# A change to a kernel

A Trainium2 kernel in Tile for eight cores. Each change is traced through the code before it is run; then its result is given, and at the end why.

## The inputs

From the reference program:

~~~python
D_MODEL = 1024
BATCH = 1
SEQ = 512
DEPTH = 1
GRID_W = 64
HEAD_DIM = 64
ATTN_HEADS = 8
ATTN_KV_HEADS = 2
ATTN_GROUP = ATTN_HEADS // ATTN_KV_HEADS
ROPE_THETA = 10000.0
Q_BLOCK = 128
HGRN_HEADS = 8
HGRN_KEY_DIM = 64
HGRN_VAL_DIM = 64
HGRN_CHUNK = 32
ATTN_WIDTH = ATTN_HEADS * HEAD_DIM
KV_WIDTH = ATTN_KV_HEADS * HEAD_DIM
HGRN_KW = HGRN_HEADS * HGRN_KEY_DIM
HGRN_VW = HGRN_HEADS * HGRN_VAL_DIM
D_FF = 2816
NORM_EPS = 1e-6
IN_SPLITS = (ATTN_WIDTH, KV_WIDTH, KV_WIDTH, HGRN_KW, HGRN_KW, HGRN_KW, HGRN_VW, HGRN_VW, D_MODEL, D_MODEL)
IN_WIDTH = 3 * KV_WIDTH + ATTN_WIDTH - KV_WIDTH + 3 * HGRN_KW + 2 * HGRN_VW + 2 * D_MODEL
kernel_name = "hybrid_gqa_axial_hgrn2_macaron"
_drawn_inputs = setup_float32
def setup_float32(seed: int = 0) -> dict:
    key = jax.random.key(0)
    ks = jax.random.split(key, 20)
    f32 = jnp.float32
    def w(k, shape, fan_in):
        return jax.random.normal(k, shape, f32) * (fan_in ** -0.5)
    def gain(k, shape):
        return 1.0 + 0.02 * jax.random.normal(k, shape, f32)
    return {
        "x": jax.random.normal(ks[0], (BATCH, SEQ, D_MODEL), f32),
        "ffn1_norm_g": gain(ks[1], (DEPTH, D_MODEL)),
        "ffn1_w_gate": w(ks[2], (DEPTH, D_MODEL, D_FF), D_MODEL),
        "ffn1_w_up": w(ks[3], (DEPTH, D_MODEL, D_FF), D_MODEL),
        "ffn1_w_down": w(ks[4], (DEPTH, D_FF, D_MODEL), D_FF),
        "mix_norm_g": gain(ks[5], (DEPTH, D_MODEL)),
        "w_in": w(ks[6], (DEPTH, D_MODEL, IN_WIDTH), D_MODEL),
        "q_norm_g": gain(ks[7], (DEPTH, HEAD_DIM)),
        "k_norm_g": gain(ks[8], (DEPTH, HEAD_DIM)),
        "hgrn_lb_logits": 0.1 * jax.random.normal(ks[9], (2, DEPTH + 1, HGRN_KW), f32),
        "hgrn_out_norm_g": gain(ks[10], (DEPTH, HGRN_VW)),
        "w_branch_attn": w(ks[11], (DEPTH, ATTN_WIDTH, D_MODEL), ATTN_WIDTH),
        "w_branch_hgrn": w(ks[12], (DEPTH, HGRN_VW, D_MODEL), HGRN_VW),
        "w_out": w(ks[13], (DEPTH, D_MODEL, D_MODEL), D_MODEL),
        "ffn2_norm_g": gain(ks[14], (DEPTH, D_MODEL)),
        "ffn2_w_gate": w(ks[15], (DEPTH, D_MODEL, D_FF), D_MODEL),
        "ffn2_w_up": w(ks[16], (DEPTH, D_MODEL, D_FF), D_MODEL),
        "ffn2_w_down": w(ks[17], (DEPTH, D_FF, D_MODEL), D_FF),
        "final_norm_g": gain(ks[18], (D_MODEL,)),
    }
def setup_float32(seed=0):
    import zlib
    import numpy as np
    out = dict(_drawn_inputs(seed))
    spreads = {}
    factors = {'ffn1_norm_g': 5.869,
     'mix_norm_g': 5.759,
     'q_norm_g': 8.0,
     'k_norm_g': 8.0,
     'hgrn_lb_logits': 8.0,
     'hgrn_out_norm_g': 8.0,
     'ffn2_norm_g': 7.548,
     'final_norm_g': 2.91}
    for name, (base, spread) in spreads.items():
        noise = np.random.default_rng([zlib.crc32(name.encode()), seed]).standard_normal(out[name].shape)
        drawn = base * np.exp(spread * noise) if base else spread * noise
        out[name] = __import__('jax').numpy.asarray(drawn.astype(out[name].dtype))
    for name, factor in factors.items():
        out[name] = (out[name] * factor).astype(out[name].dtype)
    return out
def setup_inputs():
    return {k: jnp.asarray(v).astype(jnp.bfloat16) for k, v in setup_float32(0).items()}
~~~

## The kernel

This version passes the check below. Parts that the changes do not touch are left out, as marked.

~~~python
import numpy as np
import ml_dtypes
import concourse.bass as bass
from concourse import mybir
from concourse.libnrt import PhysicalAddress, logical_to_physical_core_id, get_dma_mask_from_physical
BF = mybir.dt.bfloat16
F16 = mybir.dt.float16
F32 = mybir.dt.float32
AF = mybir.ActivationFunctionType
OP = mybir.AluOpType
AX = mybir.AxisListType
EPS = 1e-6
def input_shard_spec():
    w4 = ("core_b", "hbm")
    return {
        "x": (None, "core_a", None),
        "ffn1_w_gate": (None, None, w4), "ffn1_w_up": (None, None, w4), "ffn1_w_down": (None, w4, None),
        "ffn2_w_gate": (None, None, w4), "ffn2_w_up": (None, None, w4), "ffn2_w_down": (None, w4, None),
        "w_branch_attn": (None, None, "hbm"), "w_branch_hgrn": (None, None, "hbm"),
        "w_out": (None, "hbm", None),
        "hgrn_lb_logits": (None, None, "hbm"), "hgrn_out_norm_g": (None, "hbm"),
    }
def peer(arm, lg):
    base = arm.logical - arm.logical % 8
    ph = logical_to_physical_core_id(base + lg, arm.node_id_4)
    pa = PhysicalAddress.from_phys(ph, arm.node_id_4)
    return pa, get_dma_mask_from_physical(arm.pa.phys, ph)
def count(arm, lg):
    base = arm.logical - arm.logical % 8
    ph = logical_to_physical_core_id(base + lg, arm.node_id_4)
    return bin(get_dma_mask_from_physical(ph, arm.pa.phys)).count("1")
# ... lines 32 to 49 left out
def rope_consts():
    pos = np.arange(512, dtype=np.float32)
    inv = (np.float32(10000.0) ** (-np.arange(16, dtype=np.float32) / 16)).astype(np.float32)
    ang = np.concatenate([np.floor(pos / 64)[:, None] * inv, (pos % 64)[:, None] * inv], axis=1)
    return np.concatenate([np.cos(ang), np.sin(ang)], axis=1).astype(np.float32)
def kernel(tc, ins, outs):
    nc = tc.nc
    V, A, T, G, SP = nc.vector, nc.scalar, nc.tensor, nc.gpsimd, nc.sync
# ... lines 58 to 63 left out
    d_pair = nc.inline_tensor((np.tile(eye[:32, :32], (4, 4))).astype(np.float32), name="c_pair")
    d_rope = nc.inline_tensor(rope_consts(), name="c_rope")
    SYNC = mybir.DependencyInfo(mybir.DependencyClass.Sync, mybir.DependencyReason.DATA)
    with tc.sbuf_pool(name="w", bufs=1) as wp, tc.psum_pool(name="ps", bufs=5) as pp:
        def sb(shape, dt, name, tag=None):
            return wp.tile(shape, dt, name=name, tag=tag or name)
        def bank(name, dt=F32, hold=False):
            return pp.tile([128, 512] if dt == F32 else [128, 1024], dt, name=name, tag="hold" if hold else "bank", bufs=4)
        gates = {}
        def load(out, in_, gate=None):
            d = SP.dma_start(out=out, in_=in_)
            if gate is not None:
                gates.setdefault(gate, []).append(d)
            return d
        def mark(gate, inst):
            for d in gates.pop(gate, ()):
                tc.add_manual_dep(d.ins, inst.ins.name, SYNC, reason="load window " + gate)
        gv = ins["ffn1_w_gate"][0].rearrange("(k p) n -> p k n", p=128)
        uv = ins["ffn1_w_up"][0].rearrange("(k p) n -> p k n", p=128)
        gu1 = sb([128, 2, 8, 704], BF, "gu1", tag="w0")
        d1 = sb([128, 6, 1024], BF, "d1", tag="w2")
        ident = sb([128, 128], BF, "ident")
        gain_r = [sb([8, 128], BF, f"gain_r{i}") for i in range(3)]
        xin = sb([128, 2, 1024], BF, "xin", tag="b4")
        SP.dma_start(out=xin[:], in_=ins["x"][0].rearrange("(j p) c -> p j c", p=128))
        SP.dma_start(out=ident[:], in_=d_id[:, :])
        SP.dma_start(out=gu1[:, 0, :, 0:256], in_=gv[:, :, 0:256])
        for i, nm in enumerate(["ffn1_norm_g", "mix_norm_g", "ffn2_norm_g"]):
            A.dma_start(out=gain_r[i][:], in_=ins[nm][0].rearrange("(k p) -> k p", p=128))
        SP.dma_start(out=gu1[:, 1, :, 0:256], in_=uv[:, :, 0:256])
        for k in range(0, 8, 4):
            SP.dma_start(out=gu1[:, 0, k:k + 4, 256:704], in_=gv[:, k:k + 4, 256:704])
        for k in range(0, 8, 4):
            SP.dma_start(out=gu1[:, 1, k:k + 4, 256:704], in_=uv[:, k:k + 4, 256:704])
        dd = ins["ffn1_w_down"][0]
        SP.dma_start(out=d1[:, 0:5, 0:512], in_=dd[0:640, 0:512].rearrange("(k p) n -> p k n", p=128))
        SP.dma_start(out=d1[0:64, 5, :], in_=dd[640:704, :])
        SP.dma_start(out=d1[:, 0:5, 512:1024], in_=dd[0:640, 512:1024].rearrange("(k p) n -> p k n", p=128))
        pid = SP.partition_id()
        hh = pid % 2
        bb = (pid // 2) % 2
        rr = pid // 2
        xown = sb([128, 1024], BF, "xown", tag="j2")
        SP.dma_start(out=xown[:], in_=ins["x"][0][bass.ds(bb * 128, 128), :])
        wsec = {}
        for nm, o, w in (("A", 0, 512), ("B", 512, 384), ("C", 896, 512), ("D", 1408, 256), ("E", 1664, 512), ("F", 2176, 512)):
            wsec[nm] = (sb([128, 8, w], BF, "win" + nm), o, w)
        def wslice(o, w):
            for t_, o_, w_ in wsec.values():
                if o_ <= o < o_ + w_:
                    return t_[:, :, o - o_:o - o_ + w]
        wv = ins["w_in"][0].rearrange("(k p) n -> p k n", p=128)
        def load_in(dst, off, width, gate=None, part=None):
            lo, n = part or (0, width)
            load(wslice(dst, width)[:, :, lo:lo + n], wv[:, :, bass.ds(hh * width + off + lo, n)], gate)
        load_in(0, 1280, 256)
        load_in(256, 1792, 256)
        cosin = sb([128, 64], F32, "cosin")
        load(cosin[:], d_rope[bass.ds(rr * 128, 128), :])
        qg = sb([128, 2, 64], BF, "qg")
        load(qg[:, 0, :], ins["k_norm_g"][0].partition_broadcast(128))
        load(qg[:, 1, :], ins["q_norm_g"][0].partition_broadcast(128))
        lbl = sb([128, 2, 2, 256], BF, "lbl")
        load(lbl[:], ins["hgrn_lb_logits"][:, :, :].partition_broadcast(128))
        ident16 = sb([128, 128], F16, "ident16")
        load(ident16[:], d_id16[:, :])
        load_in(512, 512, 64, "gA")
        load_in(576, 640, 64, "gA")
        load_in(640, 0, 256, "g0")
        load_in(896, 768, 256, "g1")
        hcs = sb([128, 2, 896], F16, "hcs", tag="hcsx")
        load(hcs[:], d_hc[:, :, :], "g1")
        load_in(1152, 2304, 256, "g1")
        msk = sb([128, 2, 128], BF, "msk")
        load(msk[:], d_hm[:, :, :], "g1")
        hng = sb([128, 256], BF, "hng")
        load(hng[:], ins["hgrn_out_norm_g"][0].partition_broadcast(128), "g1")
        load_in(1408, 2816, 256, "g1")
        load_in(1664, 3328, 512, "g1", (0, 256))
        load_in(1664, 3328, 512, "g1", (256, 256))
        load_in(2176, 4352, 512, "g2", (0, 256))
        load_in(2176, 4352, 512, "g2", (256, 256))
        wba = sb([128, 4, 512], BF, "wba")
        wbh = sb([128, 4, 512], BF, "wbh")
        for t_, nm in ((wba, "w_branch_attn"), (wbh, "w_branch_hgrn")):
            load(t_[:, 0:2, :], ins[nm][0][bass.ds(hh * 256, 256), :].rearrange("(k p) n -> p k n", p=128), "g3")
            load(t_[:, 2:4, :], ins[nm][0][bass.ds((1 - hh) * 256, 256), :].rearrange("(k p) n -> p k n", p=128), "g3")
        wo = sb([128, 4, 1024], BF, "wo")
        wov = ins["w_out"][0].rearrange("(k p) n -> p k n", p=128)
# ... lines 153 to 171 left out
        rb1 = [sb([128, 512], BF, f"rb1{n}") for n in range(2)]
# ... lines 173 to 176 left out
        r2 = [sb([128, 512], BF, f"r2{n}") for n in range(2)]
# ... lines 178 to 188 left out
        re2 = sb([128, 3], F32, "re2")
        for i_, f_ in enumerate((1.0, 4.0)):
            G.memset(rc2[:, i_:i_ + 1], f_ / 1024)
            G.memset(re2[:, i_:i_ + 1], f_ * EPS)
        G.memset(ones[:], 1.0)
        epsb = sb([128, 1], F32, "epsb")
        G.memset(epsb[:], EPS)
        V.memset(d1[64:128, 5, :], 0.0)
        G.memset(rs[:, :, :, :, 0:64], 0.0)
        G.memset(rs[:, :, :, :, 64:66], 1.0)
        G.memset(outb[0][:], 0.0)
        G.memset(outb[1][:], 0.0)
        def rstd_of(ss, n, scale, name, eng=None):
            o = sb([128, n], F32, name)
            (eng or G).tensor_scalar(out=o[:], in0=ss, scalar1=scale, scalar2=EPS, op0=OP.mult, op1=OP.add)
            G.tensor_tensor(out=o[:], in0=o[:], in1=nhalf[:, 0:n], op=OP.pow)
            return o
        def lrstd(ss, n, scale, name):
            o = sb([128, n], F32, name)
            A.activation(o[:], ss, AF.Ln, scale=scale, bias=epsb[:, 0:1])
            A.activation(o[:], o[:], AF.Exp, scale=-0.5)
            return o
        with tc.collective(replica_groups=[list(range(8))],
                           shared_outs=[ra1[0][:], ra1[1][:], rb1[0][:], rb1[1][:], kv[:], rs[:], oa[:], oh[:], r2[0][:], r2[1][:], hxo[:], ryo[:], x2r[:], r3[0][:], r3[1][:], outb[0][:], outb[1][:]], sems=22) as cc, \
                tc.manual_schedule(engines={mybir.EngineType.PE, mybir.EngineType.Activation, mybir.EngineType.DVE, mybir.EngineType.Pool}):
            sem = cc.sems
            POOL = [mybir.EngineType.Pool]
            LAG, NLOC = 3, 5
# ... lines 217 to 219 left out
            def switch(lag=LAG):
                idx = len(sent)
                sent.append({})
                lo, done[0] = done[0], max(done[0], idx - lag + 1)
                for arm in tc.SwitchCoreId(POOL, n=128):
                    key = (arm.logical, arm.pa.phys)
                    for i_ in range(lo, idx - lag + 1):
                        drain(arm, key, i_)
                    yield (arm, idx, key)
            def drain(arm, key, i):
                if i >= 0 and sent[i].get(key):
                    n_, srcs = sent[i][key]
                    cc.wait_inc(local[i % NLOC], n_, acquire_for_writing=srcs, block_collective=True)
            def send(ctx, lg, dst, src, s):
                arm, idx, key = ctx
                pa, mask = peer(arm, lg)
                cc.remote_dma(dst, src, remote_sem=s, pid=pa.pnc, routing_id=pa.rid, dma_engine_mask=mask, local_sem=local[idx % NLOC])
                n_, srcs = sent[idx].get(key, (0, []))
                sent[idx][key] = (n_ + bin(mask).count("1"), srcs + [src])
            def warm(n, name, hold=True):
                b_ = bank(name, hold=hold)
                return [T.matmul(b_[:], lhsT=wu[:, 0:128], rhs=wu[:], start=True, stop=True) for _ in range(n)][0]
# ... lines 242 to 246 left out
            xT = sb([128, 8, 2, 128], BF, "xT", tag="c4")
            px = [bank("pxa", BF), bank("pxb", BF)]
            for q_ in range(2):
                for j in range(2):
                    for k in range(4 * q_, 4 * q_ + 4):
                        o_ = 256 * (k % 4) + 128 * j
                        T.transpose(px[q_][:, o_:o_ + 128], xin[:, j, 128 * k:128 * k + 128], ident[:])
                if q_ == 0:
                    gp = bank("gp", BF)
                    gains = sb([128, 8], F32, "gains")
                    T.transpose(gp[:, 0:8], gain_r[0][:], ident[0:8, 0:8])
                    A.activation(gains[:], gp[:, 0:8], AF.Copy)
            for q_ in range(2):
                V.tensor_tensor(out=xT[:, 2 * q_:2 * q_ + 2].rearrange("p k j t -> p k (j t)"), in0=px[0][:, 512 * q_:512 * q_ + 512].rearrange("p (k t) -> p k t", k=2),
                                in1=gains[:, 2 * q_:2 * q_ + 2].unsqueeze(2).to_broadcast([128, 2, 256]), op=OP.mult)
            for k in range(4):
                A.activation(xT[:, 4 + k].rearrange("p j t -> p (j t)"), px[1][:, 256 * k:256 * k + 256], AF.Copy, scale=gains[:, 4 + k:5 + k])
            A.activation(junk[:], xin[:, 0, :], AF.Square, accum_out=ss1[:, 0:1])
            V.scalar_tensor_tensor(out=junk2[:], in0=xin[:, 1, :], scalar=1.0, in1=xin[:, 1, :], op0=OP.mult, op1=OP.mult, accum_out=ss1[:, 1:2])
            rs1 = rstd_of(ss1[:], 2, 1.0 / 1024, "rs1")
            dg = sb([128, 2, 128], F32, "dg")
            for j in range(2):
                V.tensor_scalar(out=dg[:, j, :], in0=ident[:], scalar1=rs1[:, j:j + 1], scalar2=None, op0=OP.mult)
            R = sb([128, 256], F32, "R")
            hTt = [sb([128, 2, n_, 128], BF, f"hT{i}") for i, n_ in enumerate((2, 2, 1, 1))]
            hT = [(hTt[0], 0), (hTt[0], 1), (hTt[1], 0), (hTt[1], 1), (hTt[2], 0), (hTt[3], 0)]
            V.memset(hTt[3][64:128], 0.0)
            sg = sb([128, 6, 256], BF, "sg", tag="a3")
            gs = sb([128, 6, 256], F32, "gs", tag="g6")
            for c in range(3):
                blks = [(2 * c, 128), (2 * c + 1, 128 if c < 2 else 64)]
                bg = bank(f"bg{c}")
                bu = bank(f"bu{c}")
                parts = [(128, 2 * c, 2)] if c < 2 else [(128, 4, 1), (64, 5, 1)]
                vw = lambda b_, mw, m, nb_: b_[0:mw, 256 * (m - 2 * c):256 * (m - 2 * c) + 256 * nb_].rearrange("p (a t) -> p a t", a=nb_)
                rbc = lambda mw, nb_: R[0:mw, :].unsqueeze(1).to_broadcast([mw, nb_, 256])
                for w_, b_ in ((0, bg), (1, bu)):
                    for i, (m, mw) in enumerate(blks):
                        for k in (0, 1, 4, 5, 2, 3, 6, 7):
                            o_ = 128 * m
                            T.matmul(b_[0:mw, 256 * i:256 * i + 256], lhsT=gu1[:, w_, k, o_:o_ + mw], rhs=xT[:, k].rearrange("p j t -> p (j t)"),
                                     start=(k == 0), stop=(k == 7))
                    if c == 0 and w_ == 1:
                        pR = bank("pR", hold=True)
                        T.matmul(pR[:, 0:256], lhsT=ones[:], rhs=dg[:].rearrange("p j t -> p (j t)"), start=True, stop=True)
                        V.tensor_copy(R[:], pR[:, 0:256])
                    for w2, (mw, m, nb_) in [(w2, p_) for w2 in (([], [0, 1])[w_] if c == 0 else [w_]) for p_ in parts]:
                        if w2 == 0:
                            V.tensor_tensor(out=gs[0:mw, m:m + nb_, :], in0=vw(bg, mw, m, nb_), in1=rbc(mw, nb_), op=OP.mult)
                            A.activation(sg[0:mw, m:m + nb_, :], gs[0:mw, m:m + nb_, :], AF.Silu)
                            V.tensor_tensor(out=gs[0:mw, m:m + nb_, :], in0=sg[0:mw, m:m + nb_, :], in1=rbc(mw, nb_), op=OP.mult)
                        else:
                            for j in range(2):
                                V.tensor_tensor(out=hT[m][0][0:mw, bass.ds(blk if j else 1 - blk, 1), :, :].rearrange("p o a t -> p (o a) t"),
                                                in0=vw(bu, mw, m, nb_)[:, :, 128 * j:128 * j + 128], in1=gs[0:mw, m:m + nb_, 128 * j:128 * j + 128], op=OP.mult)
            gp2 = bank("gp2", BF)
            gains2 = sb([128, 24], F32, "gains2")
            for i in (1, 2):
                T.transpose(gp2[:, 8 * i:8 * i + 8], gain_r[i][:], ident[0:8, 0:8])
            V.tensor_copy(gains2[:, 8:24], gp2[:, 8:24])
            ropeA = sb([128, 2, 64], F32, "ropeA")
            ropeB = sb([128, 2, 64], F32, "ropeB")
            nsin = sb([128, 32], F32, "nsin")
            lbd = sb([128, 2, 256], F32, "lbd")
            lbt = sb([128, 512], F32, "lbt")
            G.tensor_scalar(out=nsin[:], in0=cosin[:, 32:64], scalar1=-1.0, scalar2=None, op0=OP.mult)
            for i in range(2):
                for half in range(2):
# ... lines 315 to 319 left out
            for j in range(2):
                for c0, w in ((0, 512), (512, 512)) if j == 0 else ((0, 512), (512, 256), (768, 256)):
                    n = c0 // 512
                    bd = bank(f"bd{j}{c0}", hold=True)
                    for m in range(6):
                        mm = T.matmul(bd[:, 0:w], lhsT=hT[m][0][:, j, hT[m][1], :], rhs=d1[:, m, c0:c0 + w],
                                      start=(m == 0), stop=(j == 0 and m == 5))
                        if j == 0 and n == 1 and m == 3:
                            mark("gA", mm)
                        if j == 1 and n == 0 and m == 2:
                            mark("g0", mm)
                        if c0 == 768 and m == 5:
                            mark("g1", mm)
                    if j == 1:
                        T.matmul(bd[:, 0:w], lhsT=ident[:], rhs=ra1[n][:, c0 - 512 * n:c0 - 512 * n + w], start=False, stop=True)
                    sc_ = 1.0 if j == 0 else 0.5
                    A.activation(p1[:, j, c0:c0 + w], bd[:, 0:w], AF.Copy, scale=sc_)
                    for ctx in switch():
                        arm = ctx[0]
                        lg = arm.logical % 8
                        if j == 0:
                            s_ = sem[0 if n == 0 else 19]
                            send(ctx, lg ^ 2, ra1[n][:], p1[:, 0, c0:c0 + w], s_)
                            cc.wait_inc(s_, count(arm, lg ^ 2), acquire=[ra1[n][:]])
                        else:
                            s_ = sem[1 if n == 0 else 12]
                            send(ctx, lg ^ 1, rb1[n][:, c0 - 512 * n:c0 - 512 * n + w], p1[:, 1, c0:c0 + w], s_)
                            if c0 != 512:
                                cc.wait_inc(s_, (1 if n == 0 else 2) * count(arm, lg ^ 1), acquire=[rb1[n][:]])
                if j == 0:
                    A.activation(lbt[:], lbd[:].rearrange("p a b -> p (a b)"), AF.Tanh, scale=0.5)
                    V.tensor_scalar(out=lbt[:], in0=lbt[:], scalar1=-0.25, scalar2=-0.25, op0=OP.mult, op1=OP.add)
            def col(s_, o, w):
                return s_[o // 512][:, o % 512:o % 512 + w] if isinstance(s_, list) else s_[:, o:o + w]
            def hx_stage(bs, s_, first, last, qs=(0, 1)):
                for q_ in qs:
                    for k in range(4 * q_, 4 * q_ + 4):
                        mm = T.matmul(bs[q_][:, 128 * (k % 4):128 * (k % 4) + 128], lhsT=col(s_, 128 * k, 128), rhs=ident[:],
                                      start=(first and k % 4 == 0), stop=last, skip_group_check=True)
                return mm
            def bx_stage(bx, s_, first, last, qs=(0, 1)):
                for q_ in qs:
                    mm = T.matmul(bx[q_][:], lhsT=ident[:], rhs=col(s_, 512 * q_, 512), start=first, stop=last, skip_group_check=True)
                return mm
            def hx_evac(hx, bs, gcol, q_):
                V.tensor_tensor(out=hx[:, 4 * q_:4 * q_ + 4, :], in0=bs[q_][:].rearrange("p (k t) -> p k t", k=4),
                                in1=gains2[:, gcol + 4 * q_:gcol + 4 * q_ + 4].unsqueeze(2).to_broadcast([128, 4, 128]), op=OP.mult)
            def square(ss, src, q_):
                A.activation(junk[:, 512 * q_:512 * q_ + 512], src, AF.Square, accum_out=ss[:, q_:q_ + 1])
            def row_rstd(ss, name):
                rr_ = sb([128, 2], F32, name + "r")
                V.scalar_tensor_tensor(out=rr_[:], in0=ss[:, 0:1].to_broadcast([128, 2]), scalar=ss[:, 1:2], in1=rc2[:, 0:2], op0=OP.add, op1=OP.mult)
                V.tensor_tensor(out=rr_[:], in0=rr_[:], in1=re2[:, 0:2], op=OP.add)
                G.tensor_tensor(out=rr_[:], in0=rr_[:], in1=nhalf[:, 0:2], op=OP.pow)
                return rr_
            hx1 = sb([128, 8, 128], BF, "hx1")
            x1 = sb([128, 1024], BF, "hx1x")
            t1 = sb([128, 1024], F32, "t1", tag="g6")
            ss1x = sb([128, 2], F32, "hx1ss")
            bs1 = [bank("hx1a"), bank("hx1b")]
            hx_stage(bs1, xown, True, False)
            hx_stage(bs1, p1[:, 1, :], False, False)
            hx_stage(bs1, rb1, False, True)
            for q_ in range(2):
                c_ = slice(512 * q_, 512 * q_ + 512)
                V.tensor_tensor(out=t1[:, c_], in0=xown[:, c_], in1=p1[:, 1, c_], op=OP.add)
            for q_ in range(2):
                c_ = slice(512 * q_, 512 * q_ + 512)
                V.tensor_tensor(out=x1[:, c_], in0=t1[:, c_], in1=rb1[q_][:], op=OP.add)
            hx_evac(hx1, bs1, 8, 0)
            square(ss1x, x1[:, 0:512], 0)
            for k in range(4):
                A.activation(hx1[:, 4 + k, :], bs1[1][:, 128 * k:128 * k + 128], AF.Copy, scale=gains2[:, 12 + k:13 + k])
            square(ss1x, x1[:, 512:1024], 1)
            rx2 = row_rstd(ss1x, "hx1")
            rx, rxh = rx2[:, 0:1], rx2[:, 1:2]
            def proj(o, w, b_, lo=0):
                for k in range(8):
                    mm = T.matmul(b_[:, lo:lo + w], lhsT=hx1[:, k, :], rhs=wslice(o, w)[:, k, :], start=(k == 0), stop=(k == 7))
                return mm
            b1 = bank("pf")
            proj(0, 512, b1)
            b2 = bank("pa")
            proj(512, 384, b2)
            th = sb([128, 512], F32, "th", tag="thx")
            A.activation(th[:], b1[:], AF.Tanh, scale=rxh)
            A.preload_act_table_set("natural_log_exp_and_others")
            kf = sb([128, 512], F32, "kf")
# ... lines 408 to 431 left out
            def rope(E_, lo, n, tb):
                a_ = akq[:, lo:lo + n, :]
                if tb == 0:
                    E_.tensor_tensor(out=ra[:, lo:lo + n, :], in0=a_, in1=ropeA[:, tb, :].unsqueeze(1).to_broadcast([128, n, 64]), op=OP.mult)
                for half in range(2):
                    E_.tensor_tensor(out=rb[:, lo:lo + n, 32 * half:32 * half + 32], in0=akq[:, lo:lo + n, 32 - 32 * half:64 - 32 * half],
                                     in1=ropeB[:, tb, 32 * half:32 * half + 32].unsqueeze(1).to_broadcast([128, n, 32]), op=OP.mult)
# ... lines 439 to 479 left out
            def kmm(d, p):
                bk = bank(f"bk{d}{p}")
                mm = T.matmul(bk[:], lhsT=lf[:, 256 * d + 128 * p:256 * d + 128 * p + 128], rhs=hcs[:, d, 0:512], start=True, stop=True)
                A.activation(eK[:, d, p, :], bk[:], AF.Exp)
                return mm
# ... lines 485 to 527 left out
            P = sb([128, 4, 512], F16, "P", tag="a4")
            PT = sb([128, 4, 4, 128], F16, "PT", tag="b4")
# ... lines 530 to 537 left out
            def kq(d):
                for p in range(2):
                    V.tensor_tensor(out=kK[:, d, p], in0=eK[:, d, p, :].rearrange("q (n s) -> q n s", n=4),
                                    in1=qkT[:, 2 + 2 * d + p, :].unsqueeze(1).to_broadcast([128, 4, 128]), op=OP.mult)
                    (V if d == 0 else G).tensor_tensor(out=q12[:, d, p], in0=eQ[:, d, p, :].rearrange("q (a t) -> q a t", a=2),
                                    in1=qkT[:, p, :].unsqueeze(1).to_broadcast([128, 2, 128]), op=OP.mult)
            bsa = []
            def score(hd, hold=False):
                e, p = hd % 2, hd // 2
                b_ = bank(f"sa{hd}", hold=hold)
                bsa.append(b_)
                T.matmul(b_[:], lhsT=qT[64 * e:64 * e + 64, p, :], rhs=kv[64 * e:64 * e + 64, :, 0:128], start=True, stop=True)
            def maxof(hd):
                V.tensor_reduce(out=mx[:, hd:hd + 1], in_=bsa[hd][:], axis=AX.X, op=OP.max)
            def nbexp(pr):
                V.scalar_tensor_tensor(out=nb[:, 2 * pr:2 * pr + 2], in0=mx[:, 2 * pr:2 * pr + 2], scalar=-1.0, in1=qsc[:, 2 * pr:2 * pr + 2], op0=OP.mult, op1=OP.mult)
                for hd in range(2 * pr, 2 * pr + 2):
                    A.activation(P[:, hd, :], bsa[hd][:], AF.Exp, scale=qsc[:, hd:hd + 1], bias=nb[:, hd:hd + 1], accum_out=sums[:, hd:hd + 1])
            st = sb([128, 2, 2, 64], F32, "st")
            S = sb([128, 2, 2, 64], BF, "S")
            def dec(i):
                return rs[:, i, :, :, 64:65].to_broadcast([128, 2, 2, 64])
# ... lines 560 to 564 left out
            def smm(d):
                for p in range(2):
                    for n in range(4):
                        for e in range(2):
                            i = 2 * p + d
                            T.matmul(sc[e][:, 128 * i + 32 * n:128 * i + 32 * n + 32], lhsT=kK[64 * e:64 * e + 64, d, p, n, :],
                                     rhs=q12[64 * e:64 * e + 64, d, p, 0, 32 * n:32 * n + 32], start=True, stop=True)
# ... lines 572 to 593 left out
            def mask(e):
                V.scalar_tensor_tensor(out=sT[:, e].rearrange("q p d t -> q p (d t)"), in0=sc[e][:].rearrange("q (p x) -> q p x", p=2), scalar=1e30,
                                       in1=msk[:].rearrange("q d t -> q (d t)").unsqueeze(1).to_broadcast([128, 2, 256]), op0=OP.min, op1=OP.mult)
            def pt(pr):
                bt = bank(f"bt{pr}", F16)
                for i in range(8):
                    hd, j = 2 * pr + i // 4, i % 4
                    T.transpose(bt[:, 128 * i:128 * i + 128], P[:, hd, 128 * j:128 * j + 128], ident16[:])
                return bt
            mask(0)
            mask(1)
            bgb = bank("pgb", hold=True)
            def gbh(lo, hi):
                for k in range(lo, hi):
                    T.matmul(bgb[:], lhsT=hx1[:, k, :], rhs=wslice(2176, 512)[:, k, :], start=(k == 0), stop=(k == 7))
            bt0 = pt(0)
            for _ in range(3):
                T.matmul(bgb[:], lhsT=wu[:, 0:128], rhs=wu[:], start=True, stop=True)
            V.tensor_copy(PT[:, 0:2].rearrange("q a b c -> q (a b c)"), bt0[:])
            bh = [bank("bhe"), bank("bho")]
            for e in range(2):
                for p in range(2):
                    hd = 2 * p + e
                    o_ = bh[e][:, 64 * p:64 * p + 64]
                    for d in range(2):
                        T.matmul(o_, lhsT=sT[:, e, p, d, :], rhs=hi[:, 64 * hd:64 * hd + 64], start=(d == 0 and p == 0), stop=False, skip_group_check=True)
            for p in range(2):
                for e in range(2):
                    for d in range(2):
                        mm = T.matmul(bh[e][:, 64 * p:64 * p + 64], lhsT=q12[64 * e:64 * e + 64, d, p, 1, :], rhs=S[64 * e:64 * e + 64, d, p, :],
                                      start=False, stop=(d == 1), skip_group_check=True)
            bt1 = pt(1)
            gbh(0, 6)
            so = sb([128, 2, 2, 64], F32, "so")
            sso = sb([128, 4], F32, "sso")
            of = sb([128, 2, 2, 64], F32, "of", tag="ehx")
            bhv = [bh[e][:, 0:128].rearrange("q (p x) -> q p x", p=2) for e in range(2)]
            for e in range(2):
                for p in range(2):
                    A.activation(so[:, p, e, :], bhv[e][:, p, :], AF.Square, accum_out=sso[:, 2 * p + e:2 * p + e + 1])
            ro = lrstd(sso[:], 4, 1.0 / 64, "ro")
            A.activation(PT[:, 2:3].rearrange("q a b c -> q (a b c)"), bt1[:, 0:512], AF.Copy)
            for e in (1, 0):
                V.tensor_tensor(out=of[:, :, e, :], in0=bhv[e], in1=sgn[:].rearrange("q (p e x) -> q p e x", p=2, e=2)[:, :, e, :], op=OP.mult)
            A.preload_act_table_set("silu_and_others")
            V.tensor_copy(PT[:, 3:4].rearrange("q a b c -> q (a b c)"), bt1[:, 512:1024])
            og = sb([128, 256], BF, "og")
            V.tensor_tensor(out=og[:].rearrange("q (a b) -> q a b", a=4), in0=of[:].rearrange("q a b c -> q (a b) c"), in1=ro[:].unsqueeze(2).to_broadcast([128, 4, 64]), op=OP.mult)
            V.reciprocal(rsum[:], sums[:])
            ph = bank("pho", BF)
            for p in range(2):
                T.transpose(ph[:, 128 * p:128 * p + 128], og[:, 128 * p:128 * p + 128], ident[:])
# ... lines 646 to 649 left out
                send(ctx, lg ^ 1, oh[:, 2:4, :], oh[:, 0:2, :], sem[5])
                cc.wait_inc(sem[5], count(arm, lg ^ 1), acquire=[oh[:, 2:4, :]])
            bo = bank("bo")
            for hd in range(4):
                for j in range(4):
                    T.matmul(bo[:, 64 * hd:64 * hd + 64], lhsT=PT[:, hd, j, :], rhs=kv[:, j, 128:192], start=(j == 0), stop=(j == 3))
            gbh(6, 8)
            ob = sb([128, 4, 64], BF, "ob")
            V.tensor_tensor(out=ob[:], in0=bo[:, 0:256].rearrange("q (a b) -> q a b", a=4), in1=rsum[:].unsqueeze(2).to_broadcast([128, 4, 64]), op=OP.mult)
            po = bank("po", BF)
            for p in range(2):
                T.transpose(po[:, 128 * p:128 * p + 128], ob[:, 2 * p:2 * p + 2, :].rearrange("q a b -> q (a b)"), ident[:])
            V.tensor_copy(oa[:, 0:2, :].rearrange("q a b -> q (a b)"), po[:, 0:256])
            for ctx in switch():
                arm = ctx[0]
                lg = arm.logical % 8
                send(ctx, lg ^ 1, oa[:, 2:4, :], oa[:, 0:2, :], sem[4])
                cc.wait_inc(sem[4], count(arm, lg ^ 1), acquire=[oa[:, 2:4, :]])
            tga = sb([128, 512], BF, "tga")
            tgb = sb([128, 512], BF, "tgb")
            A.activation(tgb[:], bgb[:], AF.Tanh, scale=rxh)
            A.activation(tga[:], bga[:], AF.Tanh, scale=rxh)
            hx2 = sb([128, 8, 128], BF, "hx2")
            bs2 = [bank("hx2a", hold=True), bank("hx2b", hold=True)]
            mark("g4", hx_stage(bs2, x1, True, False))
            warm(2, "wud", hold=False)
            yh = bank("yh")
            ya = [bank("ya0"), bank("ya1")]
            for k in range(4):
                T.matmul(yh[:], lhsT=oh[:, k, :], rhs=wbh[:, k, :], start=(k == 0), stop=(k == 3))
            for q_ in range(2):
                for k in range(4):
                    T.matmul(ya[q_][:, 0:256], lhsT=oa[:, k, :], rhs=wba[:, k, 256 * q_:256 * q_ + 256], start=(k == 0), stop=(k == 3))
            m1 = sb([128, 512], BF, "m1", tag="ex")
            m2 = sb([128, 512], BF, "m2", tag="kx")
            V.scalar_tensor_tensor(out=m2[:], in0=tgb[:], scalar=1.0, in1=yh[:], op0=OP.add, op1=OP.mult)
            for q_ in range(2):
                V.scalar_tensor_tensor(out=m1[:, 256 * q_:256 * q_ + 256], in0=tga[:, 256 * q_:256 * q_ + 256], scalar=1.0, in1=ya[q_][:, 0:256], op0=OP.add, op1=OP.mult)
            pm = [bank("pma"), bank("pmb")]
            mT = sb([128, 4, 128], BF, "mT")
            for q_ in range(2):
                for k in range(2 * q_, 2 * q_ + 2):
                    for i, m_ in enumerate((m2, m1)):
                        T.matmul(pm[q_][:, 128 * (k % 2):128 * (k % 2) + 128], lhsT=m_[:, 128 * k:128 * k + 128], rhs=ident[:],
                                 start=(i == 0), stop=(i == 1))
                A.activation(mT[:, 2 * q_:2 * q_ + 2].rearrange("q a b -> q (a b)"), pm[q_][:, 0:256], AF.Copy, scale=0.5)
            p2 = sb([128, 1024], BF, "p2", tag="q12x")
            bx2 = [bank("hx2c", hold=True), bank("hx2d", hold=True)]
            bx_stage(bx2, x1, True, False)
            for c0, w in ((0, 512), (512, 256), (768, 256)):
                n = c0 // 512
                bw = bank(f"bw{c0}")
                for k in range(4):
                    T.matmul(bw[:, 0:w], lhsT=mT[:, k, :], rhs=wo[:, k, c0:c0 + w], start=(k == 0), stop=(k == 3))
                A.activation(p2[:, c0:c0 + w], bw[:, 0:w], AF.Copy)
                for ctx in switch():
                    arm = ctx[0]
                    lg = arm.logical % 8
                    send(ctx, lg ^ 1, r2[n][:, c0 - 512 * n:c0 - 512 * n + w], p2[:, c0:c0 + w], sem[6 + 5 * n])
                    if c0 != 512:
                        cc.wait_inc(sem[6 + 5 * n], (1 + n) * count(arm, lg ^ 1), acquire=[r2[n][:]])
            x2 = sb([128, 1024], BF, "hx2x", tag="j2")
            ss2x = sb([128, 2], F32, "hx2ss")
            mark("g5", hx_stage(bs2, p2, False, False))
            bx_stage(bx2, p2, False, False)
            for q_ in range(2):
                hx_stage(bs2, r2, False, True, (q_,))
                bx_stage(bx2, r2, False, True, (q_,))
            for q_ in range(2):
                hx_evac(hx2, bs2, 16, q_)
                square(ss2x, bx2[q_][:], q_)
            ry2 = row_rstd(ss2x, "hx2")
            ry = ry2[:, 0:1]
            for ctx in switch():
                arm = ctx[0]
                lg = arm.logical % 8
                send(ctx, lg ^ 2, hxo[:], hx2[:], sem[7])
                cc.wait_inc(sem[7], count(arm, lg ^ 2), acquire=[hxo[:]])
            for q_ in range(2):
                V.tensor_copy(x2[:, 512 * q_:512 * q_ + 512], bx2[q_][:])
            ry8 = sb([128, 8], F32, "ry8")
            V.tensor_copy(ry8[:], ry.to_broadcast([128, 8]))
            for ctx in switch():
                arm = ctx[0]
                lg = arm.logical % 8
                h = lg & 1
                send(ctx, lg ^ 2, ryo[:], ry8[:], sem[8])
                b = (lg >> 1) & 1
                for t_ in (2 * h, 2 * h + 1):
                    for q_ in range(4):
                        send(ctx, (lg & 4) | t_, x2r[32 * q_:32 * q_ + 32, b, :], x2[32 * t_:32 * t_ + 32, 256 * q_:256 * q_ + 256], sem[10])
                cc.wait_inc(sem[8], count(arm, lg ^ 2), acquire=[ryo[:]])
                cc.wait_inc(sem[10], sum(4 * count(arm, (lg & 4) | (2 * b_) | ((lg & 3) >> 1)) for b_ in range(2)), acquire=[x2r[:]])
            s2 = sb([128, 2, 704], BF, "s2", tag="a3")
            h2 = sb([128, 2, 768], BF, "h2", tag="hcsx")
            G.memset(h2[:, :, 704:768], 0.0)
            G.memset(d2[64:128, 5, :], 0.0)
            h2T = [sb([128, 2, 4, 128], BF, "h2Ta", tag="thx"), sb([128, 2, 2, 128], BF, "h2Tb")]
            def gu(j, o, w, mid=None):
                hx, r_ = ((hxo, ryo[:, 0:1]), (hx2, ry))[j]
                bb_ = [bank(f"bg2{j}{o}"), bank(f"bu2{j}{o}")]
                for i in range(2):
                    for k in range(8):
                        mm = T.matmul(bb_[i][:, 0:w], lhsT=hx[:, k, :], rhs=gu2[:, i, k, o:o + w], start=(k == 0), stop=(k == 7))
                    if i == 0:
                        A.activation(s2[:, j, o:o + w], bb_[0][:, 0:w], AF.Silu, scale=r_)
                        if mid:
                            mid()
                V.scalar_tensor_tensor(out=h2[:, j, o:o + w], in0=bb_[1][:, 0:w], scalar=r_, in1=s2[:, j, o:o + w], op0=OP.mult, op1=OP.mult)
                return mm
            def tr(j, lo):
                bt2 = bank(f"bt2{j}{lo}", BF)
                slot = bass.ds(blk if j == 1 else 1 - blk, 1)
                if lo == 0:
                    for m in range(4):
                        T.transpose(bt2[:, 128 * m:128 * m + 128], h2[:, j, 128 * m:128 * m + 128], ident[:])
                    V.tensor_copy(h2T[0][:, slot, :, :].rearrange("q o a b -> q (o a b)"), bt2[:, 0:512])
                else:
                    for m in range(2):
                        T.transpose(bt2[:, 128 * m:128 * m + 128], h2[:, j, 512 + 128 * m:640 + 128 * m], ident[:])
                    V.tensor_copy(h2T[1][:, slot, :, :].rearrange("q o a b -> q (o a b)"), bt2[:, 0:256])
# ... lines 771 to 773 left out
            y = [sb([128, 256], BF, f"y{i}") for i in range(2)]
            def down(j, c0, w, after=None):
                bd2 = bank(f"bd2{j}{c0}", hold=True)
                for m in range(6):
# ... lines 778 to 791 left out
            def fin_a(j):
                fin[j] = bank(f"fin{j}")
                T.matmul(fin[j][:, 0:256], lhsT=ident[:], rhs=x2r[:, j, :], start=True, stop=False)
                for t_ in range(4):
                    T.matmul(fin[j][:, 0:256], lhsT=ident[:], rhs=r3[j][:, t_, :], start=False, stop=(t_ == 3))
# ... lines 797 to 836 left out
~~~

## The check

Each version is built for the chip and then run in the instruction-level simulator with its race detector on. The run must end, and the outputs must be finite and agree with the reference within bounds. A version can fail by a data race, a semaphore race, a deadlock, NaN or inf, wrong values, a read of memory that it has not written, or a refusal by the build. The simulator fills memory that was never written with NaN and refuses most reads of bytes that still belong to an earlier tile. Tile gives a tile its slot at its first write; tiles of one tag take their slots in the order in which the code first writes them, while other ready work may be reordered; a deadlock over slots is found when the kernel is built.

## Change 1, to the kernel above

~~~diff
--- before.py
+++ after.py
@@ -97,7 +97,7 @@
             SP.dma_start(out=gu1[:, 1, k:k + 4, 256:704], in_=uv[:, k:k + 4, 256:704])
         dd = ins["ffn1_w_down"][0]
         SP.dma_start(out=d1[:, 0:5, 0:512], in_=dd[0:640, 0:512].rearrange("(k p) n -> p k n", p=128))
-        SP.dma_start(out=d1[0:64, 5, :], in_=dd[640:704, :])
+        SP.dma_start(out=d1[64:128, 5, :], in_=dd[640:704, :])
         SP.dma_start(out=d1[:, 0:5, 512:1024], in_=dd[0:640, 512:1024].rearrange("(k p) n -> p k n", p=128))
         pid = SP.partition_id()
         hh = pid % 2
@@ -129,8 +129,8 @@
         load(ident16[:], d_id16[:, :])
         load_in(512, 512, 64, "gA")
         load_in(576, 640, 64, "gA")
-        load_in(640, 0, 256, "g0")
-        load_in(896, 768, 256, "g1")
+        load_in(640, 0, 256, "gA")
+        load_in(896, 768, 256, "g0")
         hcs = sb([128, 2, 896], F16, "hcs", tag="hcsx")
         load(hcs[:], d_hc[:, :, :], "g1")
         load_in(1152, 2304, 256, "g1")
@@ -193,7 +193,7 @@
         G.memset(ones[:], 1.0)
         epsb = sb([128, 1], F32, "epsb")
         G.memset(epsb[:], EPS)
-        V.memset(d1[64:128, 5, :], 0.0)
+        V.memset(d1[0:64, 5, :], 0.0)
         G.memset(rs[:, :, :, :, 0:64], 0.0)
         G.memset(rs[:, :, :, :, 64:66], 1.0)
         G.memset(outb[0][:], 0.0)
@@ -270,35 +270,48 @@
             R = sb([128, 256], F32, "R")
             hTt = [sb([128, 2, n_, 128], BF, f"hT{i}") for i, n_ in enumerate((2, 2, 1, 1))]
             hT = [(hTt[0], 0), (hTt[0], 1), (hTt[1], 0), (hTt[1], 1), (hTt[2], 0), (hTt[3], 0)]
-            V.memset(hTt[3][64:128], 0.0)
+            V.memset(hTt[3][0:64], 0.0)
             sg = sb([128, 6, 256], BF, "sg", tag="a3")
             gs = sb([128, 6, 256], F32, "gs", tag="g6")
+            xk = [xT[:, k].rearrange("p j t -> p (j t)") for k in range(8)]
+            KO = (0, 1, 4, 5, 2, 3, 6, 7)
+            def silu_up(p0, p1_, m, nb_, src_g, src_u, q0, stage):
+                rbc = R[p0:p1_, :].unsqueeze(1).to_broadcast([p1_ - p0, nb_, 256])
+                rbq = R[q0:q0 + p1_ - p0, :].unsqueeze(1).to_broadcast([p1_ - p0, nb_, 256])
+                q1 = q0 + p1_ - p0
+                if stage == 0:
+                    V.tensor_tensor(out=gs[p0:p1_, m:m + nb_, :], in0=src_g, in1=rbc, op=OP.mult)
+                    A.activation(sg[q0:q1, m:m + nb_, :], gs[p0:p1_, m:m + nb_, :], AF.Silu)
+                    V.tensor_tensor(out=gs[q0:q1, m:m + nb_, :], in0=sg[q0:q1, m:m + nb_, :], in1=rbq, op=OP.mult)
+                else:
+                    for j in range(2):
+                        V.tensor_tensor(out=hT[m][0][q0:q1, bass.ds(blk if j else 1 - blk, 1), :, :].rearrange("p o a t -> p (o a) t"),
+                                        in0=src_u[:, :, 128 * j:128 * j + 128], in1=gs[q0:q1, m:m + nb_, 128 * j:128 * j + 128], op=OP.mult)
+            def view(b_, nb_, p0=0, p1_=128):
+                return b_[p0:p1_, 0:256 * nb_].rearrange("p (a t) -> p a t", a=nb_)
             for c in range(3):
-                blks = [(2 * c, 128), (2 * c + 1, 128 if c < 2 else 64)]
+                nb_ = 2 if c < 2 else 1
                 bg = bank(f"bg{c}")
                 bu = bank(f"bu{c}")
-                parts = [(128, 2 * c, 2)] if c < 2 else [(128, 4, 1), (64, 5, 1)]
-                vw = lambda b_, mw, m, nb_: b_[0:mw, 256 * (m - 2 * c):256 * (m - 2 * c) + 256 * nb_].rearrange("p (a t) -> p a t", a=nb_)
-                rbc = lambda mw, nb_: R[0:mw, :].unsqueeze(1).to_broadcast([mw, nb_, 256])
                 for w_, b_ in ((0, bg), (1, bu)):
-                    for i, (m, mw) in enumerate(blks):
-                        for k in (0, 1, 4, 5, 2, 3, 6, 7):
-                            o_ = 128 * m
-                            T.matmul(b_[0:mw, 256 * i:256 * i + 256], lhsT=gu1[:, w_, k, o_:o_ + mw], rhs=xT[:, k].rearrange("p j t -> p (j t)"),
+                    for i in range(nb_):
+                        for k in KO:
+                            T.matmul(b_[:, 256 * i:256 * i + 256], lhsT=gu1[:, w_, k, 128 * (2 * c + i):128 * (2 * c + i) + 128], rhs=xk[k],
                                      start=(k == 0), stop=(k == 7))
                     if c == 0 and w_ == 1:
                         pR = bank("pR", hold=True)
                         T.matmul(pR[:, 0:256], lhsT=ones[:], rhs=dg[:].rearrange("p j t -> p (j t)"), start=True, stop=True)
                         V.tensor_copy(R[:], pR[:, 0:256])
-                    for w2, (mw, m, nb_) in [(w2, p_) for w2 in (([], [0, 1])[w_] if c == 0 else [w_]) for p_ in parts]:
-                        if w2 == 0:
-                            V.tensor_tensor(out=gs[0:mw, m:m + nb_, :], in0=vw(bg, mw, m, nb_), in1=rbc(mw, nb_), op=OP.mult)
-                            A.activation(sg[0:mw, m:m + nb_, :], gs[0:mw, m:m + nb_, :], AF.Silu)
-                            V.tensor_tensor(out=gs[0:mw, m:m + nb_, :], in0=sg[0:mw, m:m + nb_, :], in1=rbc(mw, nb_), op=OP.mult)
-                        else:
-                            for j in range(2):
-                                V.tensor_tensor(out=hT[m][0][0:mw, bass.ds(blk if j else 1 - blk, 1), :, :].rearrange("p o a t -> p (o a) t"),
-                                                in0=vw(bu, mw, m, nb_)[:, :, 128 * j:128 * j + 128], in1=gs[0:mw, m:m + nb_, 128 * j:128 * j + 128], op=OP.mult)
+                        silu_up(0, 128, 0, 2, view(bg, 2), None, 0, 0)
+                    if c > 0 and w_ == 0:
+                        silu_up(0, 128, 2 * c, nb_, view(bg, nb_), None, 0, 0)
+                    if w_ == 1:
+                        silu_up(0, 128, 2 * c, nb_, None, view(bu, nb_), 0, 1)
+            bt_ = bank("bgu")
+            for k in KO:
+                T.matmul(bt_[:, 0:256], lhsT=gu1[:, :, k, 640:704], rhs=xk[k], start=(k == 0), stop=(k == 7))
+            silu_up(0, 64, 5, 1, view(bt_, 1, 0, 64), None, 64, 0)
+            silu_up(0, 64, 5, 1, None, view(bt_, 1, 64, 128), 64, 1)
             gp2 = bank("gp2", BF)
             gains2 = sb([128, 24], F32, "gains2")
             for i in (1, 2):
@@ -324,7 +337,7 @@
                     for m in range(6):
                         mm = T.matmul(bd[:, 0:w], lhsT=hT[m][0][:, j, hT[m][1], :], rhs=d1[:, m, c0:c0 + w],
                                       start=(m == 0), stop=(j == 0 and m == 5))
-                        if j == 0 and n == 1 and m == 3:
+                        if j == 0 and n == 0 and m == 0:
                             mark("gA", mm)
                         if j == 1 and n == 0 and m == 2:
                             mark("g0", mm)
@@ -383,10 +396,9 @@
             for q_ in range(2):
                 c_ = slice(512 * q_, 512 * q_ + 512)
                 V.tensor_tensor(out=t1[:, c_], in0=xown[:, c_], in1=p1[:, 1, c_], op=OP.add)
-            for q_ in range(2):
-                c_ = slice(512 * q_, 512 * q_ + 512)
-                V.tensor_tensor(out=x1[:, c_], in0=t1[:, c_], in1=rb1[q_][:], op=OP.add)
+            V.tensor_tensor(out=x1[:, 0:512], in0=t1[:, 0:512], in1=rb1[0][:], op=OP.add)
             hx_evac(hx1, bs1, 8, 0)
+            V.tensor_tensor(out=x1[:, 512:1024], in0=t1[:, 512:1024], in1=rb1[1][:], op=OP.add)
             square(ss1x, x1[:, 0:512], 0)
             for k in range(4):
                 A.activation(hx1[:, 4 + k, :], bs1[1][:, 128 * k:128 * k + 128], AF.Copy, scale=gains2[:, 12 + k:13 + k])
@@ -623,7 +635,7 @@
                         mm = T.matmul(bh[e][:, 64 * p:64 * p + 64], lhsT=q12[64 * e:64 * e + 64, d, p, 1, :], rhs=S[64 * e:64 * e + 64, d, p, :],
                                       start=False, stop=(d == 1), skip_group_check=True)
             bt1 = pt(1)
-            gbh(0, 6)
+            gbh(0, 4)
             so = sb([128, 2, 2, 64], F32, "so")
             sso = sb([128, 4], F32, "sso")
             of = sb([128, 2, 2, 64], F32, "of", tag="ehx")
@@ -633,10 +645,10 @@
                     A.activation(so[:, p, e, :], bhv[e][:, p, :], AF.Square, accum_out=sso[:, 2 * p + e:2 * p + e + 1])
             ro = lrstd(sso[:], 4, 1.0 / 64, "ro")
             A.activation(PT[:, 2:3].rearrange("q a b c -> q (a b c)"), bt1[:, 0:512], AF.Copy)
+            V.tensor_copy(PT[:, 3:4].rearrange("q a b c -> q (a b c)"), bt1[:, 512:1024])
             for e in (1, 0):
                 V.tensor_tensor(out=of[:, :, e, :], in0=bhv[e], in1=sgn[:].rearrange("q (p e x) -> q p e x", p=2, e=2)[:, :, e, :], op=OP.mult)
             A.preload_act_table_set("silu_and_others")
-            V.tensor_copy(PT[:, 3:4].rearrange("q a b c -> q (a b c)"), bt1[:, 512:1024])
             og = sb([128, 256], BF, "og")
             V.tensor_tensor(out=og[:].rearrange("q (a b) -> q a b", a=4), in0=of[:].rearrange("q a b c -> q (a b) c"), in1=ro[:].unsqueeze(2).to_broadcast([128, 4, 64]), op=OP.mult)
             V.reciprocal(rsum[:], sums[:])
@@ -653,7 +665,7 @@
             for hd in range(4):
                 for j in range(4):
                     T.matmul(bo[:, 64 * hd:64 * hd + 64], lhsT=PT[:, hd, j, :], rhs=kv[:, j, 128:192], start=(j == 0), stop=(j == 3))
-            gbh(6, 8)
+            gbh(4, 6)
             ob = sb([128, 4, 64], BF, "ob")
             V.tensor_tensor(out=ob[:], in0=bo[:, 0:256].rearrange("q (a b) -> q a b", a=4), in1=rsum[:].unsqueeze(2).to_broadcast([128, 4, 64]), op=OP.mult)
             po = bank("po", BF)
@@ -665,14 +677,14 @@
                 lg = arm.logical % 8
                 send(ctx, lg ^ 1, oa[:, 2:4, :], oa[:, 0:2, :], sem[4])
                 cc.wait_inc(sem[4], count(arm, lg ^ 1), acquire=[oa[:, 2:4, :]])
+            hx2 = sb([128, 8, 128], BF, "hx2")
+            bs2 = [bank("hx2a", hold=True), bank("hx2b", hold=True)]
+            gbh(6, 8)
+            mark("g4", hx_stage(bs2, x1, True, False))
             tga = sb([128, 512], BF, "tga")
             tgb = sb([128, 512], BF, "tgb")
             A.activation(tgb[:], bgb[:], AF.Tanh, scale=rxh)
             A.activation(tga[:], bga[:], AF.Tanh, scale=rxh)
-            hx2 = sb([128, 8, 128], BF, "hx2")
-            bs2 = [bank("hx2a", hold=True), bank("hx2b", hold=True)]
-            mark("g4", hx_stage(bs2, x1, True, False))
-            warm(2, "wud", hold=False)
             yh = bank("yh")
             ya = [bank("ya0"), bank("ya1")]
             for k in range(4):
@@ -694,8 +706,7 @@
                                  start=(i == 0), stop=(i == 1))
                 A.activation(mT[:, 2 * q_:2 * q_ + 2].rearrange("q a b -> q (a b)"), pm[q_][:, 0:256], AF.Copy, scale=0.5)
             p2 = sb([128, 1024], BF, "p2", tag="q12x")
-            bx2 = [bank("hx2c", hold=True), bank("hx2d", hold=True)]
-            bx_stage(bx2, x1, True, False)
+            t2 = sb([128, 1024], F32, "t2", tag="g6")
             for c0, w in ((0, 512), (512, 256), (768, 256)):
                 n = c0 // 512
                 bw = bank(f"bw{c0}")
@@ -711,13 +722,17 @@
             x2 = sb([128, 1024], BF, "hx2x", tag="j2")
             ss2x = sb([128, 2], F32, "hx2ss")
             mark("g5", hx_stage(bs2, p2, False, False))
-            bx_stage(bx2, p2, False, False)
+            hx_stage(bs2, r2, False, True)
             for q_ in range(2):
-                hx_stage(bs2, r2, False, True, (q_,))
-                bx_stage(bx2, r2, False, True, (q_,))
-            for q_ in range(2):
-                hx_evac(hx2, bs2, 16, q_)
-                square(ss2x, bx2[q_][:], q_)
+                c_ = slice(512 * q_, 512 * q_ + 512)
+                V.tensor_tensor(out=t2[:, c_], in0=x1[:, c_], in1=p2[:, c_], op=OP.add)
+            V.tensor_tensor(out=x2[:, 0:512], in0=t2[:, 0:512], in1=r2[0][:], op=OP.add)
+            hx_evac(hx2, bs2, 16, 0)
+            V.tensor_tensor(out=x2[:, 512:1024], in0=t2[:, 512:1024], in1=r2[1][:], op=OP.add)
+            square(ss2x, x2[:, 0:512], 0)
+            for k in range(4):
+                A.activation(hx2[:, 4 + k, :], bs2[1][:, 128 * k:128 * k + 128], AF.Copy, scale=gains2[:, 20 + k:21 + k])
+            square(ss2x, x2[:, 512:1024], 1)
             ry2 = row_rstd(ss2x, "hx2")
             ry = ry2[:, 0:1]
             for ctx in switch():
@@ -725,8 +740,6 @@
                 lg = arm.logical % 8
                 send(ctx, lg ^ 2, hxo[:], hx2[:], sem[7])
                 cc.wait_inc(sem[7], count(arm, lg ^ 2), acquire=[hxo[:]])
-            for q_ in range(2):
-                V.tensor_copy(x2[:, 512 * q_:512 * q_ + 512], bx2[q_][:])
             ry8 = sb([128, 8], F32, "ry8")
             V.tensor_copy(ry8[:], ry.to_broadcast([128, 8]))
             for ctx in switch():
~~~

### Trace

1. The diff, hunk by hunk.
   - `d1[64:128, 5, :]` now receives `dd[640:704, :]`, so the short block moves to the upper partitions.
   - Gates: `load_in(640, ...)` moves from g0 to gA, and `load_in(896, ...)` from g1 to g0.
   - `V.memset` now clears `d1[0:64, 5, :]`.
   - FFN1 is rewritten with `silu_up` and `view`. `hTt[3][0:64]` is zeroed, and a new bank `bgu` (tag "bank") holds gate and up of the last 64 columns.
   - `mark("gA", mm)` moves to j=0, n=0, m=0.
   - `x1` is added in halves around `hx_evac`.
   - `gbh` is split 0–4, 4–6, 6–8. The `PT[:, 3:4]` copy moves up on VectorE.
   - `hx2`, `bs2` and `hx_stage(bs2, x1, ...)` come before the two Tanh calls, and `warm(2, "wud")` goes.
   - `bx2` (two hold banks) goes. `t2` (tag g6) is new; `x2` is now added on VectorE; half of hx2 is evacuated by ScalarE; the later copies into `x2` go.

2. Short block, weights. `d1[:, 5, :]` has 704−640 = 64 real rows in partitions 64–127 and zeros in 0–63. The memset and the DMA name disjoint partitions and together fill all 128. The down product contracts `hT[5]`, which is `(hTt[3], 0)`, with `d1[:, 5, ...]`. Is partition p matched to the same feature on both sides? `hTt[3][0:64]` is memset, so partitions 64–127 must hold features 640–703 in order. Step 4 settles this.

3. The loop over c.
   - c=0: `nb_`=2, columns 0–255. At w_=0 nothing is called. At w_=1, pR and R are made, then stage 0 on bg0 and stage 1 on bu0.
   - c=1: columns 256–511, stage 0 at w_=0 and stage 1 at w_=1.
   - c=2: `nb_`=1, columns 512–639, m=4 only. `view(bg, 1)` is [128, 1, 256] and the target `hT[4]` is `hTt[2]` with one block. The output `[128, 1, 1, 128]` rearranges to [128, 1, 128], as the inputs are.

   Each product has eight matmuls in the order 0,1,4,5,2,3,6,7, with start at 0 and stop at 7. The second block of a bank starts after the first has finished, so the bits its `first_mm` clears belong to a complete sum. R is written on VectorE in the c=0, w_=1 trip, before the first `silu_up` in code. Nothing reads R unwritten.

4. The new `bgu`. `gu1[:, :, k, 640:704]` has shape [128, 2, 64]: 64 gate columns, then 64 up columns, 128 stationary columns in all. Output partitions 0–63 are thus gate and 64–127 up, in `bt_[:, 0:256]`.
   - Stage 0: `gs[0:64, 5]` = bt_[0:64] × R[0:64]. Silu reads `gs[0:64, 5]` and writes `sg[64:128, 5]`. Then `gs[64:128, 5]` = sg[64:128] × R[64:128].
   - Stage 1: src_u = bt_[64:128], multiplied by gs[64:128], into `hTt[3][64:128]` through the two dynamic slots.

   Gate column 640+i comes out on partition i and lands on 64+i. Up column 640+i is already on 64+i, and so is row 640+i of `d1`. The question of step 2 closes with agreement.

5. Legality in that block. The VectorE product with two SBUF inputs has both at partition 64, so the Trainium skill's VectorE page, which warns of inputs starting in different quadrants, is respected. The others take one input from PSUM. The ScalarE write at 64 from a read at 0 stays on 64 partitions starting at a quadrant boundary; the Trainium skill does not say that input and output must share a start. Is the stationary operand legal with two free dimensions, step 8×704 = 5632 elements? The SBUF page of the Trainium skill gives an operand step and count pairs after dim 0, and 5632 fits the 16-bit step whose failure it reports at 32768. The chip's encoding therefore has room for it. Every other printed stationary operand has a single free dimension, so whether the builder's own shape check takes two is the residual risk here.

6. Never-written bytes. `sg[0:64, 5]` is no longer written, and its only reader, the product, takes sg[64:128]. `gs[64:128, 5]` is written before stage 1 reads it. `hTt[3]`, shape [128, 2, 1, 128], gets both slots on 64–127 and the memset on 0–63.

7. Slots of tag "bank": pxa, gp, pxb, bg0, bu0, bg1, bu1, bg2, bu2, bgu, gp2. At bgu's first write four slots exist, and the readers of bg1 and bu1 precede it in code without needing bgu. gp2 likewise needs only earlier readers. No circular wait forms.

8. Gates. The new gA marker is the first down matmul, which needs `hT[0]` and `d1[:, 0, 0:512]`. Those come from FFN1 and ungated loads ahead of every gA load. Could a gated load be required by its own marker? The gA loads fill wsec B and part of C, read first by `proj(512, ...)` or later, after the whole down loop. The g0 load of 896 is marked at j=1, n=0, m=2, also before the projections. g1 still has `hcs` and others to mark. Load order gA, g0, g1 still follows marker order.

9. `x1` halves: half 0 feeds `square(..., 0)`, and half 1 is added before `square(..., 1)` in code. Both read `t1` already complete. The `PT[:, 3:4]` copy on VectorE may wait for ScalarE's copy of the other half of bt1, since that bank is shared. That copy follows `lrstd`, which needs only the squares of bh; none of these waits for the moved VectorE copy or the later `of`. No cycle.

10. `gbh`: k runs 0–3, 4–5, 6–7, start at 0 and stop at 7, all into `bgb` and all before its Tanh. No other group enters that bank in between. Now hx2a and hx2b are first written ahead of the Tanh calls. Does that wait on a hold slot still occupied by something behind it? Even if `bga` (allocation left out) occupied one, bga and pgb plus these two make four. If hx2a did need bga's slot, ScalarE's Tanh needs only `gbh(6, 8)`, placed before `hx_stage` on TensorE. That is a delay without a cycle. Dropping bx2 and wud only reduces demand; left-out `down` uses hold later, after bs2's readers.

11. The second residual. `hx_stage(bs2, r2, False, True)` follows the x1 and p2 stages; only k%4==0 of the first stage clears, so each column overwrites and then adds twice. `t2` = x1 + p2, then r2 is added by halves: the same sum as bx2. `x2` is complete before the sends that read it. `hx2[:, 4+k]` uses gains2 column 20+k, equal to 16+4·1+k of the old `hx_evac`. VectorE reads bs2[0] and ScalarE bs2[1], two banks, so no collision.

12. `t2` takes 4096 bytes in the g6 slot already sized 6144 by `gs`. Its printed predecessor `t1` is last read by `x1`, long before. `x2` shares j2 with `xown`, whose readers are the hx1 stage and `t1`, also past. Semaphore increments and waits on sem[4], [5], [6], [7], [8], [10] and [11] are unchanged, and `switch()` is called as often as before.

13. Weighing: no line reached gives a wrong value, an unread wait or an unwritten read. The riskiest new access is the two-block stationary operand of `bgu` with its shifted Silu; partition agreement closes through `d1[64:128, 5, :]` and `hTt[3][64:128]`. What remains is a build refusal of that operand, which no printed line supports. The forecast is a pass.

Verdict before the run: it passes the check (chance of passing: 82 in 100).

### Result

The version was refused by the build.

~~~text
AssertionError: matmul: the stationary operand (lhsT) lowers to [[11264, 128], [5632, 2], [1, 64]], which must be a [K, M] pattern with exactly one free dimension (got 3 dims including the partition dim); slice or rearrange lhsT so its free dims merge (the compiler back end: "RHS AP can only have one free dimension")
~~~

## Trying a fix

Step 5 of the trace named this build risk. The message's `[[11264, 128], [5632, 2], [1, 64]]` is `gu1[:, :, k, 640:704]`: 11264 = 2·8·704 elements per partition, 5632 = 8·704 from gate to up, and 64 columns of each. Storing the two tails side by side lets these dims merge.

~~~diff
--- before.py
+++ after.py
@@ -81,5 +81,5 @@
         gv = ins["ffn1_w_gate"][0].rearrange("(k p) n -> p k n", p=128)
         uv = ins["ffn1_w_up"][0].rearrange("(k p) n -> p k n", p=128)
-        gu1 = sb([128, 2, 8, 704], BF, "gu1", tag="w0")
+        gu1 = sb([128, 8, 1408], BF, "gu1", tag="w0")
         d1 = sb([128, 6, 1024], BF, "d1", tag="w2")
         ident = sb([128, 128], BF, "ident")
@@ -88,12 +88,13 @@
         SP.dma_start(out=xin[:], in_=ins["x"][0].rearrange("(j p) c -> p j c", p=128))
         SP.dma_start(out=ident[:], in_=d_id[:, :])
-        SP.dma_start(out=gu1[:, 0, :, 0:256], in_=gv[:, :, 0:256])
+        SP.dma_start(out=gu1[:, :, 0:256], in_=gv[:, :, 0:256])
         for i, nm in enumerate(["ffn1_norm_g", "mix_norm_g", "ffn2_norm_g"]):
             A.dma_start(out=gain_r[i][:], in_=ins[nm][0].rearrange("(k p) -> k p", p=128))
-        SP.dma_start(out=gu1[:, 1, :, 0:256], in_=uv[:, :, 0:256])
+        SP.dma_start(out=gu1[:, :, 768:1024], in_=uv[:, :, 0:256])
         for k in range(0, 8, 4):
-            SP.dma_start(out=gu1[:, 0, k:k + 4, 256:704], in_=gv[:, k:k + 4, 256:704])
+            SP.dma_start(out=gu1[:, k:k + 4, 256:704], in_=gv[:, k:k + 4, 256:704])
         for k in range(0, 8, 4):
-            SP.dma_start(out=gu1[:, 1, k:k + 4, 256:704], in_=uv[:, k:k + 4, 256:704])
+            SP.dma_start(out=gu1[:, k:k + 4, 1024:1408], in_=uv[:, k:k + 4, 256:640])
+        SP.dma_start(out=gu1[:, :, 704:768], in_=uv[:, :, 640:704])
         dd = ins["ffn1_w_down"][0]
         SP.dma_start(out=d1[:, 0:5, 0:512], in_=dd[0:640, 0:512].rearrange("(k p) n -> p k n", p=128))
@@ -297,5 +298,6 @@
                     for i in range(nb_):
                         for k in KO:
-                            T.matmul(b_[:, 256 * i:256 * i + 256], lhsT=gu1[:, w_, k, 128 * (2 * c + i):128 * (2 * c + i) + 128], rhs=xk[k],
+                            o_ = 768 * w_ + 128 * (2 * c + i)
+                            T.matmul(b_[:, 256 * i:256 * i + 256], lhsT=gu1[:, k, o_:o_ + 128], rhs=xk[k],
                                      start=(k == 0), stop=(k == 7))
                     if c == 0 and w_ == 1:
@@ -310,5 +312,5 @@
             bt_ = bank("bgu")
             for k in KO:
-                T.matmul(bt_[:, 0:256], lhsT=gu1[:, :, k, 640:704], rhs=xk[k], start=(k == 0), stop=(k == 7))
+                T.matmul(bt_[:, 0:256], lhsT=gu1[:, k, 640:768], rhs=xk[k], start=(k == 0), stop=(k == 7))
             silu_up(0, 64, 5, 1, view(bt_, 1, 0, 64), None, 64, 0)
             silu_up(0, 64, 5, 1, None, view(bt_, 1, 64, 128), 64, 1)
~~~

Each k row now holds gate 0–703, up 640–703, then up 0–639, so every FFN1 stationary slice is 128 adjacent columns, ending at most at 1408. The tile keeps its 22528 bytes per partition, and the loads fill all of it. One more DMA is issued. The risks are a left-out use of `gu1` in its old shape, and a later fault hidden by the refusal, such as the Silu that moves from partition 0 to 64. Both look unlikely. Chance of passing: 82 in 100.

The patched version passed the check.

The run confirms that the builder takes `gu1[:, k, 640:768]` and that the values agree, the tail's Silu from partition 0 to 64 included; no left-out line failed on the new shape, and the patched version was not run on a chip. The patch cures the fault for the check. It keeps the fused tail product; the two up loads from column 256 on each lose their last 64 columns, which one added DMA brings for all eight k. The reordered gates and additions passed with it, but no run tested them alone.

## Why change 1 failed

The deciding rule comes from the message: a stationary operand is a [K, M] pattern with exactly one free dimension. Two free dimensions longer than one element merge only where the outer step equals the inner step times the inner count, here 64; in the refused version it was 5632. Before the change, `gu1[:, w_, k, o_:o_ + mw]` fixed one `w_` and one k and took a single run of columns, so it always had one free dimension.

On a chip. The build refuses this version, so no program exists and nothing reaches a chip.

The trace in hindsight. Step 5 had the right operand and its step, and named the builder's shape check as the residual risk, but let a step that fits the encoding weigh as if it made the operand legal. The SBUF page's pairs describe operands in general; for the `lhsT` of a plain matmul like this one (no `perf_mode=DoubleRow`) the build allows only one free dimension after merging.

Step 13 called a refusal something "no printed line supports". The printed code did offer a hint: the transpose input `ob[:, 2 * p:2 * p + 2, :].rearrange("q a b -> q (a b)")` is merged into one run explicitly, and this operand could not be merged in the old layout. A hint is not the rule, which is stated by the message.

Step 4's partition arithmetic stands: the patched version keeps that mapping and passed. Step 8 has a slip without consequence: the gA loads at 512, 576 and 640 fill only wsec B, which spans 512 to 895, and C begins with the g0 load at 896. Steps 7 to 10 found no cycle, and the lines they judged stand in the patched version.

To carry over. When a change builds a matmul's stationary operand from a slice across two dimensions, write out its step and count pairs and check that the free dimensions merge into one; a step that fits the encoding does not make it an allowed `lhsT`.
